# A change to a kernel

A Trainium2 kernel in Tile for eight cores. Each change is traced through the code before it is run; then its result is given, and at the end why.

## The inputs

From the reference program:

~~~python
D_MODEL = 1024
BATCH = 1
SEQ = 512
DEPTH = 2
N_ATT_HEADS = 8
HEAD_DIM = 64
ATT_W = N_ATT_HEADS * HEAD_DIM
N_IDX_HEADS = 4
IDX_DIM = HEAD_DIM
INDEX_TOPK_MAX = 256
Q_BLOCK = 128
D_SSM = D_MODEL
SSM_HEAD_DIM = 64
N_SSM_HEADS = D_SSM // SSM_HEAD_DIM
N_GROUPS = 2
D_STATE = 128
CONV_K = 4
CHUNK = 128
CONV_CH = D_SSM + 2 * N_GROUPS * D_STATE
ROPE_THETA = 10000.0
EPS = 1e-6
NEG = -1e30
IN_SIZES = (ATT_W, HEAD_DIM, HEAD_DIM, ATT_W,
            N_IDX_HEADS * IDX_DIM, IDX_DIM, N_IDX_HEADS,
            D_SSM, CONV_CH, N_SSM_HEADS,
            D_MODEL, D_MODEL)
N_IN = sum(IN_SIZES)
kernel_name = 'hybrid_dsa_ssd_gated_merge_adaln'
_drawn_inputs = setup_float32
def setup_float32(seed: int = 0) -> dict:
    key = jax.random.key(0)
    ks = jax.random.split(key, 16)
    f32 = jnp.float32
    x = jax.random.normal(ks[0], (BATCH, SEQ, D_MODEL), f32)
    c = jax.random.normal(ks[1], (BATCH, D_MODEL), f32)
    w_ada = jax.random.normal(ks[2], (DEPTH, D_MODEL, 3 * D_MODEL), f32) * (0.5 * D_MODEL ** -0.5)
    b_ada = jax.random.normal(ks[3], (DEPTH, 3 * D_MODEL), f32) * 0.02
    norm_g = 1.0 + 0.05 * jax.random.normal(ks[4], (DEPTH, D_MODEL), f32)
    w_in = jax.random.normal(ks[5], (DEPTH, D_MODEL, N_IN), f32) * D_MODEL ** -0.5
    conv_w = jax.random.normal(ks[6], (DEPTH, CONV_K, CONV_CH), f32) * CONV_K ** -0.5
    conv_b = jax.random.normal(ks[7], (DEPTH, CONV_CH), f32) * 0.02
    dt0 = jnp.exp(jax.random.uniform(ks[8], (DEPTH, N_SSM_HEADS), f32, math.log(1e-3), math.log(1e-1)))
    dt_bias = dt0 + jnp.log(-jnp.expm1(-dt0))
    a_log = jnp.log(jax.random.uniform(ks[9], (DEPTH, N_SSM_HEADS), f32, 1.0, 16.0))
    d_skip = 1.0 + 0.1 * jax.random.normal(ks[10], (DEPTH, N_SSM_HEADS), f32)
    ssm_norm_g = 1.0 + 0.05 * jax.random.normal(ks[11], (DEPTH, D_SSM), f32)
    w_branch_a = jax.random.normal(ks[12], (DEPTH, ATT_W, D_MODEL), f32) * ATT_W ** -0.5
    w_branch_s = jax.random.normal(ks[13], (DEPTH, D_SSM, D_MODEL), f32) * D_SSM ** -0.5
    w_out = jax.random.normal(ks[14], (DEPTH, D_MODEL, D_MODEL), f32) * D_MODEL ** -0.5
    final_g = 1.0 + 0.05 * jax.random.normal(ks[15], (D_MODEL,), f32)
    return {'x': x, 'c': c, 'w_ada': w_ada, 'b_ada': b_ada, 'norm_g': norm_g, 'w_in': w_in,
            'conv_w': conv_w, 'conv_b': conv_b, 'dt_bias': dt_bias, 'a_log': a_log, 'd_skip': d_skip,
            'ssm_norm_g': ssm_norm_g, 'w_branch_a': w_branch_a, 'w_branch_s': w_branch_s,
            'w_out': w_out, 'final_g': final_g}
def setup_float32(seed=0):
    import zlib
    import numpy as np
    out = dict(_drawn_inputs(seed))
    spreads = {}
    factors = {'b_ada': 2.943, 'norm_g': 3.164, 'conv_b': 8.0, 'd_skip': 3.542, 'ssm_norm_g': 4.864}
    for name, (base, spread) in spreads.items():
        noise = np.random.default_rng([zlib.crc32(name.encode()), seed]).standard_normal(out[name].shape)
        drawn = base * np.exp(spread * noise) if base else spread * noise
        out[name] = __import__('jax').numpy.asarray(drawn.astype(out[name].dtype))
    for name, factor in factors.items():
        out[name] = (out[name] * factor).astype(out[name].dtype)
    return out
def setup_inputs():
    return {k: jnp.asarray(v).astype(jnp.bfloat16) for k, v in setup_float32(0).items()}
~~~

## The kernel

This version passes the check below. Parts that the changes do not touch are left out, as marked.

~~~python
import numpy as np
import ml_dtypes
from concourse import mybir, bass
A = mybir.AluOpType
F = mybir.ActivationFunctionType
AX = mybir.AxisListType
BF = mybir.dt.bfloat16
F32 = mybir.dt.float32
F32R = mybir.dt.float32r
G8 = [list(range(8))]
def input_shard_spec():
    s = ("core_a", "core_b", "hbm")
    return {"x": (None, s, None), "w_ada": (None, None, s)}
def _tables():
    L, hd = 512, 64
    inv = 10000.0 ** (-np.arange(0, hd, 2, dtype=np.float32) / hd)
    ang = np.arange(L, dtype=np.float32)[:, None] * inv.astype(np.float32)[None, :]
    ang = np.concatenate([ang, ang], -1)
    cos, sin = np.cos(ang), np.sin(ang)
    sgn = np.concatenate([-np.ones(32), np.ones(32)]).astype(np.float32)
    rope = np.stack([cos, sin * sgn[None]], 1).astype(np.float32)
    ropeT = np.stack([cos.T, (sin * sgn[None]).T], 1)
# ... lines 23 to 31 left out
def kernel(tc, ins, outs):
    nc = tc.nc
    V, S, T, P, SY = nc.vector, nc.scalar, nc.tensor, nc.gpsimd, nc.sync
# ... lines 35 to 46 left out
    with ExitStack() as es:
# ... lines 48 to 50 left out
        pc = es.enter_context(tc.psum_pool(name="pc", bufs=4))
        pss = es.enter_context(tc.psum_pool(name="ps", bufs=4))
        es.enter_context(tc.manual_schedule(engines={mybir.EngineType.SP, mybir.EngineType.PE, mybir.EngineType.DVE, mybir.EngineType.Activation, mybir.EngineType.Pool}))
        def cps(name):
            return pc.tile([128, 512], F32, name=name, tag="c")
        def sps(name):
            return pss.tile([128, 512], F32, name=name, tag="s")
        def exchange(stream, *items):
            with tc.collective(replica_groups=G8, shared_outs=[d for d, *_ in items], sems=len(items), stream=stream) as cc:
                for i, (d, s_, kind, pat) in enumerate(items):
                    cc.remote_dma_broadcast_einops(d, s_, remote_sem=cc.sems[i], **{kind: pat})
                for i, (d, *_) in enumerate(items):
                    cc.wait_inc(cc.sems[i], 16, acquire=[d])
        AG = ("repeat", "R p f -> S p R f")
        A2A = ("rearrange", "R p (S f) -> S p R f")
        def load(dst, src, step):
            for k in range(0, dst.shape[1], step):
                SY.dma_start(out=dst[:, k:k + step], in_=src[:, k:k + step])
        def kp(src):
            return src.rearrange("(k p) n -> p k n", p=128)
        stg = cp.tile([72, 128], BF, name="stg")
        stb = cp.tile([48, 128], BF, name="stb")
        brow = cp.tile([1, 2, 3, 128], BF, name="brow")
        cst = cp.tile([128, 5, 128], BF, name="cst")
        warm = cp.tile([1, 8], F32, name="warm")
# ... lines 76 to 78 left out
        S.dma_start(out=cst[:, 0], in_=cst_d[:, 0, :])
        wada = [wp.tile([128, 8, 384], BF, name=f"wada{l}", tag="wo1", bufs=1) for l in range(2)]
        load(wada[0], kp(ins["w_ada"][0]), 4)
        xr = ap.tile([64, 1024], BF, name="xr", tag="fc", bufs=5)
        S.dma_start(out=xr[:], in_=ins["x"][0])
        identf_t = cp.tile([128, 128], F32, name="identf")
        S.dma_start(out=stg[8:24, :], in_=ins["norm_g"].rearrange("l (k p) -> (l k) p", p=128))
        S.dma_start(out=stg[24:72, :], in_=ins["b_ada"].rearrange("l (k p) -> (l k) p", p=128))
        S.dma_start(out=identf_t[:], in_=idf_d[:, :])
        S.dma_start(out=cst[:, 1:5], in_=cst_d[:, 1:5, :])
        grp = pid // 4
        offs = [pid * 128, 1024 + grp * 128, 1280 + grp * 128]
        hp = cp.tile([128, 3, 2, 2], BF, name="hp")
        rope = cp.tile([64, 2, 64], F32, name="rope")
        causal = cp.tile([128, 256], F32, name="causal")
        ropeT = cp.tile([64, 2, 512], F32, name="ropeT")
        W = [{}, {}]
        def load_loc(l, halves=(0, 1)):
            w = W[l]
            wl = kp(w_in[l])
            if 0 in halves:
                w["loc"] = wp.tile([128, 8, 468], BF, name="wloc", tag="wloc", bufs=1)
            for kh in halves:
                ks = slice(kh * 4, kh * 4 + 4)
                for c0, c1, o in ((0, 324, 1152), (324, 452, 512), (452, 468, 4036)):
                    SY.dma_start(out=w["loc"][:, ks, c0:c1], in_=wl[:, ks, o:o + c1 - c0])
        def load_bc(l):
            W[l]["bc"] = wp.tile([128, 8, 512], BF, name="wbc", tag="wbc", bufs=1)
            load(W[l]["bc"], kp(w_in[l])[:, :, 3524:4036], 4)
        def load_col(l, a, b):
            if a == 0:
                W[l]["col"] = wp.tile([128, 8, 640], BF, name="wcol", tag="wcol", bufs=1)
            for c0, o, n in [(0, 2500 + pid * 128, 128), (128, 1476 + pid * 128, 128), (256, pid * 64, 64), (320, 640 + pid * 64, 64),
                             (384, 4052 + pid * 128, 128), (512, 5076 + pid * 128, 128)][a:b]:
                load(W[l]["col"][:, :, c0:c0 + n], kp(w_in[l])[:, :, bass.ds(o, n)], 8 if l == 0 else 4)
        gscr = cp.tile([1, 8], F32, name="gscr")
        gscb = cp.tile([1, 8], BF, name="gscb")
        def gate_on(apx):
            SY.dma_start(out=gscr[0:1, 0:1] if apx.dtype == F32 else gscb[0:1, 0:2], in_=apx)
        def load_out(l, nm):
# ... lines 119 to 121 left out
            if nm == "o":
                ts = [ap.tile([128, 4, 1024], BF, name="wo0", tag="hall1"), wp.tile([128, 4, 1024], BF, name="wo1", tag="wo1", bufs=1)]
            else:
                ts = [wp.tile([128, nk, 1024], BF, name="w" + nm, tag="w" + nm, bufs=1)]
# ... lines 126 to 134 left out
        identf = identf_t[:]
        identb = cst[:, 0, :]
        u1b, t2b, negdup = cst[:, 1, :], cst[:, 2, :], cst[:, 3, :]
        onesf_t = cp.tile([128, 128], F32, name="onesf")
        P.memset(onesf_t[:], 1.0)
        onesf = onesf_t[:]
        maskz = cp.tile([128, 2, 256], BF, name="maskz")
        P.memset(maskz[:], 0.0)
        wz = maskz[:].rearrange("p a b -> p (a b)")
        zrow = cp.tile([1, 128], BF, name="zrow")
        V.memset(zrow[:], 0.0)
        onesb = cp.tile([1, 512], BF, name="onesb")
        V.memset(onesb[:], 1.0)
        def trans(dst_ps, src, ident):
            T.transpose(dst_ps, src, ident)
        pT = pc.tile([128, 128], BF, name="pT", tag="c")
        trans(pT[:, 0:8], stg[0:8, :], identb[0:8, 0:8])
        cT = cp.tile([128, 8], F32, name="cT")
        V.tensor_copy(cT[:], pT[:, 0:8])
        th = cp.tile([128, 8], F32, name="th")
        S.activation(th[:], cT[:], F.Tanh, scale=0.5)
        sc = cp.tile([128, 8], F32, name="sc")
        sqr = ap.tile([64, 1024], BF, name="sqr", tag="fc", bufs=5)
        ssq0 = cp.tile([64, 1], F32, name="ssq0")
# ... lines 159 to 161 left out
        schl = cp.tile([128, 8, 2], BF, name="schl")
        V.tensor_copy(schl[:, :, 0], sc[:])
        V.tensor_tensor(schl[:, :, 1], sc[:], schl[:, :, 0], A.subtract)
        xT_ps = pc.tile([128, 8, 64], BF, name="xT_ps", tag="c")
        for k in range(8):
            trans(xT_ps[:, k], xr[:, k * 128:(k + 1) * 128], identb[0:64, 0:64])
        xT = ap.tile([128, 8, 64], F32, name="xT", tag="xT", bufs=2)
        V.tensor_copy(xT[:], xT_ps[:])
        prB = cp.tile([128, 48], F32, name="prB")
        hpf = cp.tile([128, 3, 2, 2], F32, name="hpf")
        Dc = cp.tile([128, 2], F32, name="Dc")
        browh = cp.tile([1, 2, 3, 128], BF, name="browh")
        mhalf = cp.tile([128, 1], F32, name="mhalf")
        V.memset(mhalf[:], -0.5)
        def rs_bcast(ms_of, n, width, name):
            ms = ap.tile([64, width], F32, name=name + "ms", tag="ms")
            V.tensor_scalar(ms[:], ms_of, 1.0 / n, 1e-6, A.mult, A.add)
            rs = ap.tile([64, width], F32, name=name + "rs", tag="rs")
            P.tensor_tensor(rs[:], ms[:], mhalf[0:64, :].to_broadcast([64, width]), A.pow)
            return rs
        def bcast_rows(rs, width, name, mk=cps):
            rb = mk(name + "rb")
            for j in range(width):
                T.matmul(rb[:, j * 64:(j + 1) * 64], lhsT=rs[:, j:j + 1].to_broadcast([64, 128]), rhs=identf[0:64, 0:64], start=True, stop=True)
            return rb
        def warmup(n):
            wps = cps("wps")
            for _ in range(n):
                T.matmul(wps[:], lhsT=wz[:, 0:128], rhs=wz[:], start=True, stop=True)
        moda = []
        def small_loads():
            for i in range(3):
                SY.dma_start(out=stb[24 + i * 8:32 + i * 8, :], in_=conv_w.rearrange("l t c -> (l t) c")[:, bass.ds(offs[i], 128)])
                SY.dma_start(out=brow[0:1, :, i, :], in_=conv_b[:, bass.ds(offs[i], 128)].unsqueeze(0))
            for i, n in enumerate(("dt_bias", "a_log", "d_skip")):
                SY.dma_start(out=hp[:, i], in_=ins[n][:, bass.ds(pid * 2, 2)].unsqueeze(0).to_broadcast([128, 2, 2]))
            SY.dma_start(out=stb[0:16, :], in_=ins["ssm_norm_g"].rearrange("l (k p) -> (l k) p", p=128))
            SY.dma_start(out=stb[16:24, :], in_=ins["final_g"].rearrange("(k p) -> k p", p=128))
        def modulation(l):
            mps = pss.tile([128, 6], F32, name="mps", tag="s")
            for m in range(3):
                for k in range(8):
                    T.matmul(mps[:, m * 2:m * 2 + 2], lhsT=wada[l][:, k, m * 128:(m + 1) * 128], rhs=schl[:, k, :], start=(k == 0), stop=(k == 7))
            modl = cp.tile([128, 3], F32, name=f"modl{l}")
            V.tensor_reduce(modl[:], mps[:].rearrange("p (a b) -> p a b", b=2), axis=AX.X, op=A.add)
            if l == 0:
                gate_on(modl[0:1, 0:1])
            ma = cp.tile([128, 8, 3], F32, name=f"moda{l}")
            exchange("m", (ma[:], modl[:], *AG))
            moda.append(ma)
# ... lines 212 to 214 left out
        prT_ps = pc.tile([128, 72], BF, name="prT_ps", tag="c")
        trans(prT_ps[:], stg[:], identb[0:72, 0:72])
        prT = cp.tile([128, 72], F32, name="prT")
# ... lines 218 to 220 left out
        xh = ap.tile([128, 8, 64], F32, name="xh", tag="fc", bufs=5)
# ... lines 222 to 225 left out
        for hf in range(2):
# ... lines 227 to 229 left out
        mod = cp.tile([128, 2, 24], F32, name="mod")
        A1 = cp.tile([128, 2, 8], F32, name="A1")
        gate = cp.tile([128, 2, 8], F32, name="gate")
        def mod_finish(l):
            V.tensor_tensor(mod[:, l].rearrange("p (r m) -> p r m", m=3), moda[l][:],
                            prT[:, 24 + 24 * l:48 + 24 * l].rearrange("p (r m) -> p r m", m=3), A.add)
            V.scalar_tensor_tensor(A1[:, l], mod[:, l, 8:16], 1.0, prT[:, 8 + 8 * l:16 + 8 * l], A.add, A.mult)
            V.tensor_scalar(gate[:, l], mod[:, l, 16:24], 0.5, None, A.mult)
        def late_params():
            ps_ = pc.tile([128, 48], BF, name="prB_ps", tag="c")
            trans(ps_[:], stb[:], identb[0:48, 0:48])
            V.tensor_copy(hpf[:], hp[:])
            S.activation(hpf[:, 1], hpf[:, 1], F.Exp)
            V.tensor_copy(Dc[0:64, :], hpf[0:64, 2, :, 0])
            V.tensor_copy(Dc[64:128, :], hpf[64:128, 2, :, 1])
            V.tensor_scalar(browh[:], brow[:], 0.5, None, A.mult)
            V.tensor_scalar(hpf[:, 1], hpf[:, 1], -1.0, None, A.mult)
            prps.append(ps_)
        prps = []
        def late_params2():
            V.tensor_copy(prB[:, 0:24], prps[0][:, 0:24])
            V.tensor_scalar(prB[:, 24:48], prps[0][:, 24:48], 0.5, None, A.mult)
        def bc(apx):
            return apx.unsqueeze(2).to_broadcast([128, apx.shape[1], 64])
        def rowsum(dst, sq, ks):
            for k in ks:
                T.matmul(dst, lhsT=sq[:, k], rhs=onesf[:, 0:1] if sq.dtype == F32 else t2b[:, 127:128], start=(k == ks[0]), stop=(k == ks[-1]))
        def split_hl(src, dst):
            V.tensor_copy(dst[:, 0], src)
            V.tensor_tensor(dst[:, 1], src, dst[:, 0], A.subtract)
        def projT(ps_of, wt, cs, ks, rhs, np_, first=0, last=None):
            last = last or (lambda c, k: k == ks[-1])
            for c in cs:
                for k in ks:
                    T.matmul(ps_of(c), lhsT=wt(k, c * 128), rhs=rhs[:, 0:np_, k, :], start=(k == first), stop=last(c, k))
        dgs = {}
        def build_dg(l, i):
            dg = ap.tile([128, 4, 128], F32R if l == 0 else BF, name="dg", tag="dg", bufs=3)
            col = 24 + i * 8 + l * 4
            for t in range(4):
                if l == 0 and i != 2:
                    S.activation(dg[:, t], identf, F.Copy, scale=prB[:, col + t:col + t + 1])
                else:
                    P.tensor_scalar(dg[:, t], identf, prB[:, col + t:col + t + 1], None, A.mult)
            dgs[i] = dg
        xsum = [None]
        xdz = []
        TK = [[9, 4, 8, 1, 3, 0, 0, 0, 0], [3, 5, 8, 1, 3, 1, 1, 1, 1]]
        rs0 = None
        for l in range(2):
            hp_prec = l == 0
            AD = F32 if hp_prec else BF
            SD = F32R if hp_prec else BF
            npass = 2 if hp_prec else 1
            PW = 64 * npass
            w = W[l]
            hl = ap.tile([128, 2, 8, 64], BF, name="hl", tag="hl")
            if l == 0:
                h = ap.tile([128, 8, 64], F32, name="h", tag="fc", bufs=5)
                hli = ap.tile([128, 8, 2, 64], BF, name="hli", tag="fs", bufs=4)
# ... lines 290 to 299 left out
            else:
# ... lines 301 to 304 left out
                Q2 = ap.tile([2, 468], F32, name="Q2")
                S.activation(Q2[:], Qp[0:2, 0:468], F.Copy)
                ko = (4, 5, 6, 7, 0, 1, 2, 3)
                for k in ko:
                    if k == 1:
                        rb = bcast_rows(rs1, 1, "n1")
                    T.matmul(loc[:, 0:468], lhsT=hli[:, k].rearrange("p i f -> p (i f)"), rhs=w["loc"][:, k], start=(k == ko[0]), stop=(k == ko[-1]))
                Qs = cps("Qs")
                T.matmul(Qs[0:64, 0:468], lhsT=onesf[0:2, 0:64], rhs=Q2[:], start=True, stop=True)
                rbs = ap.tile([128, 64], F32, name="rbs", tag="rd")
# ... lines 315 to 318 left out
            hall = [ap.tile([128, 8, 8, 64], BF, name=f"hall{i}", tag=f"hall{i}") for i in range(npass)]
# ... lines 320 to 323 left out
            xz = ap.tile([128, 4, 2, 128], SD, name="xdz", tag="xdz")
# ... lines 325 to 331 left out
            def bcproj(cs):
                projT(lambda c: bcp[:, c * PW:(c + 1) * PW], lambda k, c0: w["bc"][:, k, c0:c0 + 128], cs, range(8), hl, npass)
            ll = ap.tile([64, 468], F32, name="ll", tag="fs", bufs=4)
            for c0, c1 in ((0, 320), (320, 468)):
                S.activation(ll[:, c0:c1], loc[64:128, c0:c1], F.Copy)
            def llsum(cs):
                V.tensor_tensor(ll[:, cs], ll[:, cs], loc[0:64, cs], A.add)
                if l == 1:
                    V.scalar_tensor_tensor(ll[:, cs], ll[:, cs], rs1[:], Qs[0:64, cs], A.mult, A.add)
            llsum(slice(0, 320))
            if l == 1:
                bcproj(range(4))
            def rope_rows(dst, src, nh, tag):
                s3 = src.rearrange("p (h d) -> p h d", d=64)
                B = ap.tile([64, nh, 64], F32, name="ropeB", tag=tag)
                V.tensor_tensor(dst, s3, rope[:, 0:1, :].to_broadcast([64, nh, 64]), A.mult)
                V.tensor_tensor(B[:, :, 0:32], s3[:, :, 32:64], rope[:, 1:2, 0:32].to_broadcast([64, nh, 32]), A.mult)
                V.tensor_tensor(B[:, :, 32:64], s3[:, :, 0:32], rope[:, 1:2, 32:64].to_broadcast([64, nh, 32]), A.mult)
                V.tensor_tensor(dst, dst, B[:], A.add)
            qk = ap.tile([64, 6, 64], F32, name="qk", tag="qk")
            rope_rows(qk[:, 0:5], ll[:, 0:320], 5, "ropeB5")
            V.tensor_copy(qk[:, 5], qk[:, 4])
            llsum(slice(320, 468))
            warmup(6)
            tp = cps("tp")
            trans(tp[:, 0:64], qk[:, 4:6].rearrange("p a b -> p (a b)"), identf[0:64, 0:64])
            trans(tp[:, 64:128], qk[:, 0:2].rearrange("p a b -> p (a b)"), identf[0:64, 0:64])
            trans(tp[:, 128:192], qk[:, 2:4].rearrange("p a b -> p (a b)"), identf[0:64, 0:64])
            def cmm(pp, i, ps, ks=range(8)):
                for k in ks:
                    T.matmul(pp[:], lhsT=w["col"][:, k, i * 128:(i + 1) * 128], rhs=hall[ps][:, :, k, :], start=(k == 0 and ps == 0), stop=(k == 7 and ps == npass - 1))
            def cproj(i, pp):
                for ps in range(npass):
                    cmm(pp, i, ps)
                return pp
            xsp = sps("xsp")
            if l == 1:
                warmup(1)
            cmm(xsp, 0, 0)
            wi = ap.tile([128, 4], F32, name="wi", tag="wi")
            dtl = ap.tile([128, 16], F32, name="dtl", tag="dtl")
            kvs = ap.tile([128, 128], AD, name="kvs", tag="kvs")
# ... lines 374 to 377 left out
            for hf in range(2):
                hs = slice(hf * 64, hf * 64 + 64)
                S.activation(kvs[hs, 64:128], ll[:, 388:452], F.Copy)
            kr = ap.tile([64, 2, 64], F32, name="kr", tag="kr")
            kiT = ap.tile([128, 64], F32, name="kiT", tag="kiT")
            V.tensor_copy(kiT[:], tp[:, 0:64])
            rope_rows(kr[:, 0:1], ll[:, 324:388], 1, "ropeB1")
            V.tensor_copy(kr[:, 1], kr[:, 0])
            qiT = ap.tile([128, 2, 64], F32, name="qiT", tag="qiT")
            V.tensor_copy(qiT[:].rearrange("p a b -> p (a b)"), tp[:, 64:192])
            kia = ap.tile([128, 8, 64], F32, name="kia", tag="kia")
            dta = ap.tile([128, 8, 2], F32, name="dta", tag="dta")
# ... lines 390 to 397 left out
            kva = ap.tile([128, 8, 128], AD, name="kva", tag="kva")
# ... lines 399 to 401 left out
            bcl = ap.tile([128, 256], AD, name="bcl", tag="bcl")
            bca = ap.tile([128, 8, 256], AD, name="bca", tag="big")
# ... lines 404 to 410 left out
            else:
                exchange("ki", *kix, bcx)
                gate_on(kva[0:1, 0, 0:2])
                for nm in "sao":
                    load_out(1, nm)
            def convin(i, src):
                xp = ap.tile([128, 515], SD, name=f"xp{i}", tag="xp", bufs=2)
                V.memset(xp[:, 0:3].bitcast(F32) if hp_prec else xp[:, 0:3], 0.0)
                S.activation(xp[:, 3:515] if i == 0 else xp[:, 3:515].rearrange("p (r f) -> p r f", f=64), src, F.Copy)
                return xp
            def conv(i, xp, odt):
                dg = dgs[i]
                cv = sps(f"cv{i}")
                for t in range(4):
                    T.matmul(cv[:], lhsT=dg[:, t], rhs=xp[:, t:t + 512], start=(t == 0), stop=False)
                T.matmul(cv[:], lhsT=browh[0:1, l, i], rhs=onesb[0:1, :], start=False, stop=True)
                tt = ap.tile([128, 512], F32, name="tt", tag="fs", bufs=4)
                S.activation(tt[:], cv[:], F.Tanh)
                o = ap.tile([128, 512], odt, name=f"cvo{i}", tag=f"cvo{i}")
                V.scalar_tensor_tensor(o[:], tt[:], 1.0, cv[:], A.add, A.mult)
                return o
# ... lines 432 to 437 left out
            if l == 0:
                bcproj(range(4))
                warmup(4)
                cmm(xsp, 0, 1)
            rl = []
            for b in range(2):
                r = ap.tile([128, 2, 256], F32, name="relu", tag="relu", bufs=2)
# ... lines 445 to 451 left out
            for hh in (0, 2, 1, 3):
                ns = ap.tile([128, 256], F32, name="score", tag="score", bufs=2)
# ... lines 454 to 458 left out
            if l == 0:
                late_params()
            if l == 0:
                gate_on(kvs[0:1, 0:1])
                load_col(0, 2, 3)
                load_col(0, 3, 4)
                gate_on(bcl[0:1, 0:1])
                SY.dma_start(out=ropeT[:], in_=ropeT_d[:, :, :])
                load_col(0, 1, 2)
# ... lines 468 to 471 left out
            ml = ap.tile([128, 128], F32, name="ml", tag="ml")
            tk = [score, 0]
            def topk(n):
                for _ in range(n):
                    i = tk[1] // 2
                    if tk[1] >= 31:
                        return
                    if tk[1] % 2 == 0:
                        V.max(ml[:, i * 8:i * 8 + 8], tk[0][:])
                    else:
                        nx = ap.tile([128, 256], F32, name="work", tag="work", bufs=2)
                        V.match_replace(nx[:], ml[:, i * 8:i * 8 + 8], tk[0][:], -3e38)
                        tk[0] = nx
                    tk[1] += 1
            tks = iter(TK[l])
            def topseg():
                topk(next(tks))
            dx = ap.tile([128, 4, 2], F32, name="dx", tag="dx")
# ... lines 490 to 492 left out
            da = ap.tile([128, 4, 2], F32, name="da", tag="da")
# ... lines 494 to 496 left out
            dw = ap.tile([128, 4, 2], F32, name="dw", tag="dw")
            V.tensor_scalar(dw[:], da[:], 2.0, None, A.add)
            V.reciprocal(dw[:], dw[:])
            dy = ap.tile([128, 4, 2], F32, name="dy", tag="dy")
            V.scalar_tensor_tensor(dy[:], da[:], 2.0, dw[:], A.mult, A.mult)
            for _ in range(2):
                ey = ap.tile([128, 4, 2], F32, name="ey", tag="ey")
                S.activation(ey[:], dy[:], F.Exp, scale=-1.0)
                topk(1)
                V.scalar_tensor_tensor(ey[:], da[:], 1.0, ey[:], A.add, A.mult)
                V.scalar_tensor_tensor(dy[:], ey[:], -1.0, dy[:], A.add, A.add)
            if l == 0:
                late_params2()
                for i in range(3):
                    build_dg(0, i)
            xp0 = convin(0, xsp[:])
            dt = ap.tile([128, 4, 2], F32, name="dt", tag="dt")
            V.scalar_tensor_tensor(dt[:], dx[:], 0.0, dy[:], A.max, A.add)
            adt = ap.tile([128, 4, 2], F32, name="adt", tag="adt")
            topk(1)
            V.tensor_tensor(adt[:], dt[:], hpf[:, 1, l].unsqueeze(1).to_broadcast([128, 4, 2]), A.mult)
            ahl = ap.tile([128, 2, 4, 2], BF, name="ahl", tag="ahl")
# ... lines 519 to 521 left out
            qp = cps("qp")
            cproj(2, qp)
            nap = cps("nap")
            for i in range(2):
                T.matmul(nap[:, 0:8], lhsT=t2b, rhs=ahl[:, i].rearrange("p c h -> p (c h)"), start=(i == 0), stop=(i == 1))
            T.matmul(nap[:, 8:16], lhsT=onesf, rhs=adt[:].rearrange("p c h -> p (c h)"), start=True, stop=True)
            qs = ap.tile([128, 512], BF, name="qs", tag="qs")
            tga = ap.tile([64, 512], F32, name="tga", tag="fs", bufs=4)
            S.activation(tga[:], qp[64:128, :], F.Tanh, scale=0.5)
            gsr = ap.tile([64, 512], AD, name="gsr", tag="mr", bufs=4)
            V.scalar_tensor_tensor(gsr[:], tga[:], 1.0, qp[64:128, :], A.add, A.mult)
            rot = ap.tile([64, 512], F32, name="rot", tag="fs", bufs=4)
            for hf in range(2):
                S.activation(rot[hf * 32:hf * 32 + 32, :], qp[32 - hf * 32:64 - hf * 32, :], F.Copy)
            q1 = ap.tile([64, 512], F32, name="q1", tag="fs", bufs=4)
            S.activation(q1[:], qp[0:64, :], F.Copy)
            nacs = ap.tile([128, 4, 2], F32, name="nacs", tag="nacs")
            V.tensor_scalar(nacs[:].rearrange("p c h -> p (c h)"), nap[:, 0:8], -1.0, None, A.mult)
            cd = ap.tile([128, 4, 2], F32, name="cd", tag="cd")
# ... lines 541 to 544 left out
            qall = ap.tile([128, 8, 64], BF, name="qall", tag="qall")
            gar = ap.tile([64, 8, 64], AD, name="gar", tag="gar")
# ... lines 547 to 550 left out
            E = []
            for hh in range(2):
                sg = cps("sg")
                e = ap.tile([128, 4, 128], F32, name="E", tag="ex", bufs=4)
# ... lines 555 to 570 left out
            def maskcalc():
                topk(31)
                mlB = ap.tile([64, 128], F32, name="mlB", tag="mlB")
                V.tensor_copy(mlB[:], ml[64:128, ::-1])
                V.tensor_tensor(mlB[:], mlB[:], ml[0:64, :], A.max)
                Tm = ap.tile([64, 1], F32, name="Tm", tag="Tm")
                V.tensor_reduce(Tm[:], mlB[:], axis=AX.X, op=A.min)
                Td = ap.tile([128, 1], F32, name="Td", tag="Td")
                for hf in range(2):
                    V.tensor_scalar(Td[hf * 64:hf * 64 + 64], Tm[:], -1e29, None, A.max)
                for hf in range(2):
                    V.tensor_scalar(maskz[hf * 64:hf * 64 + 64, hf], score[hf * 64:hf * 64 + 64], Td[hf * 64:hf * 64 + 64], None, A.is_lt)
            def masks():
                for g in range(4):
                    T.matmul(lgs[g][:], lhsT=negdup, rhs=maskz[:].rearrange("p a b -> p (a b)"), start=False, stop=True)
# ... lines 586 to 596 left out
            btp = pss.tile([128, 512], F32 if hp_prec else BF, name="btp", tag="s")
# ... lines 598 to 607 left out
            tt = ap.tile([128, 512], F32, name="tt", tag="fs", bufs=4)
            zc = ap.tile([128, 512], F32, name="zc", tag="fs", bufs=4)
# ... lines 610 to 612 left out
            cbs = ap.tile([128, 512], F32, name="cbs", tag="fs", bufs=4)
            S.activation(cbs[:], cb[:], F.Copy)
            bk = ap.tile([128, 3, 128], BF, name="bk", tag="bk")
            S.activation(bk[:].rearrange("p c n -> p (c n)"), btp[:, 0:384], F.Copy)
            X = ap.tile([128, 512], F32, name="X", tag="ex", bufs=4)
# ... lines 618 to 622 left out
            M = []
            for hh in range(2):
                m = ap.tile([128, 4, 128], SD, name="M", tag="mr", bufs=4)
# ... lines 626 to 628 left out
            sz = ap.tile([128, 512], F32, name="sz", tag="sz")
            if l == 1:
                P.tensor_tensor(sz[:], tt[:], zc[:], A.mult)
            xd2 = ap.tile([128, 4, 128], BF, name="xd2", tag="xd2")
# ... lines 633 to 641 left out
            def lgqk(g):
                lg = cps(f"lg{g}")
                for i in range(npass):
                    T.matmul(lg[:], lhsT=qall[:, 2 * g:2 * g + 2, :].rearrange("p a b -> p (a b)"), rhs=kall[i], start=(i == 0), stop=False)
                lgs.append(lg)
            glt = {}
            def glproj(i, passes):
                if i not in glt:
                    glt[i] = (ap.tile([128, 512], AD, name=f"tg{i}", tag="mr", bufs=4), sps(f"gp{i}"))
                for ps in passes:
                    cmm(glt[i][1], 3 + i, ps)
            def gltanh(i):
                S.activation(glt[i][0][:], glt[i][1][:], F.Tanh, scale=0.5)
# ... lines 655 to 672 left out
            for c in range(3):
                pn = ap.tile([128, 128], SD, name="pv", tag="pv", bufs=3)
# ... lines 675 to 691 left out
            y1 = ap.tile([128, 512], F32, name="y1", tag="fs", bufs=4)
# ... lines 693 to 696 left out
            yx = ap.tile([128, 384], F32, name="yx", tag="fs", bufs=4)
# ... lines 698 to 701 left out
            y2 = ap.tile([128, 512], F32, name="y2", tag="y2")
            V.scalar_tensor_tensor(y2[:], y1[:], 0.5, sz[:], A.mult, A.mult)
            yg = ap.tile([128, 8, 64], F32, name="yg", tag="yg")
# ... lines 705 to 714 left out
            gts = ap.tile([128, 2, 8, 64], AD, name="gts", tag="big")
            vv = ap.tile([128, 4, 64], AD, name="vv", tag="vv")
            sga = ap.tile([128, 4, 64], AD, name="sga", tag="sga")
# ... lines 718 to 722 left out
            yn = ap.tile([128, 8, 64], F32, name="yn", tag="fs", bufs=4)
            P.tensor_tensor(yn[:], yg[:], bc(prB[:, 8 * l:8 + 8 * l]), A.mult)
            pr, sms = [], []
            def softmax1(g):
                mx = ap.tile([128, 1], F32, name="mx", tag="mx", bufs=2)
                V.reduce_max(mx[:], lgs[g][:], axis=AX.X)
                V.tensor_scalar(mx[:], mx[:], -0.125, None, A.mult)
                p = ap.tile([128, 512], AD, name="p", tag="ex", bufs=4)
                sm = ap.tile([128, 1], F32, name="sm", tag="sm", bufs=2)
                S.activation(p[:], lgs[g][:], F.Exp, bias=mx[:], scale=0.125, accum_out=sm[:])
                pr.append(p)
                sms.append(sm)
            def softmax2(g):
                rc = ap.tile([128, 1], F32, name="rc", tag="rc", bufs=2)
                V.reciprocal(rc[:], sms[g][:])
                V.tensor_scalar(pr[g][:], pr[g][:], rc[:], None, A.mult)
            m2 = ap.tile([128, 512], F32, name="m2", tag="y2")
            def yspart(hf):
                ysp = sps("ysp")
                projT(lambda c: ysp[:, (c - hf * 4) * PW:(c - hf * 4 + 1) * PW], w["s"], range(hf * 4, hf * 4 + 4), range(8), ynhl, npass)
                pv4 = ysp[:, 0:4 * PW].rearrange("p (c i f) -> p c i f", i=npass, f=64)
                src = pv4[:, :, 0]
                if npass == 2:
                    t_ = ap.tile([128, 4, 64], F32, name="gtmp", tag="fs", bufs=4)
                    S.activation(t_[:], pv4[:, :, 0], F.Copy)
                    V.tensor_tensor(t_[:], t_[:], pv4[:, :, 1], A.add)
                    src = t_[:]
                V.scalar_tensor_tensor(m2[:, hf * 256:hf * 256 + 256].rearrange("p (c f) -> p c f", f=64), gts[:, 1, hf * 4:hf * 4 + 4], 1.0, src, A.add, A.mult)
            og = ap.tile([128, 4, 64], F32, name="og", tag="og")
            oghl = ap.tile([128, 2, 4, 64], BF, name="oghl", tag="oghl")
            pts, ptps = [], []
            def ptrans(g):
                ptp = pc.tile([128, 512], AD, name="ptp", tag="c")
                for t in range(4):
                    trans(ptp[:, t * 128:(t + 1) * 128], pr[g][:, t * 128:(t + 1) * 128], idl)
                ptps.append(ptp)
            def ptcopy(g):
                pt = ap.tile([128, 512], AD, name="pt", tag="mr", bufs=4)
                if g % 2:
                    V.tensor_copy(pt[:], ptps[g][:])
                else:
                    S.activation(pt[:], ptps[g][:], F.Copy)
                pts.append(pt)
            def pvmul(g):
                gl = slice(g * 128, g * 128 + 128)
                for t in range(4):
                    T.matmul(op[:, gl], lhsT=vv[:, t], rhs=pts[g][:, t * 128:(t + 1) * 128], start=(t == 0), stop=(t == 3))
            def ogate(gs):
                for e in range(2):
                    es_ = slice(e * 64, e * 64 + 64)
                    V.scalar_tensor_tensor(og[es_, gs], op[:].rearrange("p (g e f) -> p g e f", e=2, f=64)[:, gs, e], 0.5, sga[es_, gs], A.mult, A.mult)
                V.tensor_copy(oghl[:, 0, gs], og[:, gs])
                if npass == 2:
                    V.tensor_tensor(oghl[:, 1, gs], og[:, gs], oghl[:, 0, gs], A.subtract)
            ynhl = ap.tile([128, 2, 8, 64], BF, name="ynhl", tag="ynhl")
            def ynorm():
                yb = bcast_rows(yrs, 2, f"y{l}", sps)
                ybs = ap.tile([128, 128], F32, name="ybs", tag="work", bufs=2)
                S.activation(ybs[:], yb[:, 0:128], F.Copy)
                for g in range(2):
                    gs = slice(g * 4, g * 4 + 4)
                    P.tensor_tensor(yn[:, gs], yn[:, gs], ybs[:, g * 64:g * 64 + 64].unsqueeze(1).to_broadcast([128, 4, 64]), A.mult)
            def ysplit():
                for g in range(2):
                    gs = slice(g * 4, g * 4 + 4)
                    S.activation(ynhl[:, 0, gs], yn[:, gs], F.Copy)
                    if npass == 2:
                        P.tensor_tensor(ynhl[:, 1, gs], yn[:, gs], ynhl[:, 0, gs], A.subtract)
# ... lines 791 to 793 left out
            ysq = ap.tile([128, 8, 64], AD, name="ysq", tag="fs", bufs=4)
            S.activation(ysq[:], yg[:], F.Square)
            yss = sps("yss")
# ... lines 797 to 801 left out
            for g in range(2):
                rowsum(yss[0:64, g:g + 1], ysq, range(g * 4, g * 4 + 4))
            yrs = rs_bcast(yss[0:64, 0:2], 512, 2, f"y{l}")
            if l == 0:
                gltanh(1)
# ... lines 807 to 813 left out
            ynorm()
# ... lines 815 to 821 left out
            if l == 0:
                glproj(0, range(npass))
                gltanh(0)
                exchange("g", (gts[:, 0], glt[0][0][:], *A2A))
            if l == 0:
                mod_finish(1)
                shl = ap.tile([128, 8, 2], BF, name="shl")
                split_hl(mod[:, 1, 0:8], shl[:].rearrange("p k i -> p i k"))
            op = pss.tile([64, 512], F32, name="op", tag="s")
# ... lines 831 to 849 left out
            mg = ap.tile([128, 8, 64], F32, name="mg", tag="fc", bufs=5)
            mghl = ap.tile([128, 2, 8, 64], BF, name="mghl", tag="mghl")
            xn = ap.tile([128, 8, 64], F32, name="xT", tag="xT", bufs=2)
            xsq = ap.tile([128, 8, 64], F32 if l == 0 else BF, name="xsq", tag="fc", bufs=5)
# ... lines 854 to 869 left out
            if l == 1:
                fh = ap.tile([128, 8, 64], F32, name="fh", tag="fc", bufs=5)
            def xoc(c):
                return xo[c // 4][:, (c % 4) * PW:(c % 4 + 1) * PW]
            if l == 0:
                Qp = cps("Qp")
                def qmm(a, b):
                    for k in range(a, b):
                        T.matmul(Qp[0:2, 0:468], lhsT=shl[:, k], rhs=W[1]["loc"][:, k], start=(k == 0), stop=(k == 7))
# ... lines 879 to 881 left out
            def xo3(hf):
                return xo[hf][:, 0:4 * PW].rearrange("p (c i f) -> p c i f", i=npass, f=64)
            ksl = [slice(0, 4), slice(4, 8)]
            xus = [ap.tile([128, 4, 64], F32, name=f"xu{hf}", tag="fs", bufs=4) for hf in range(2)]
            if l == 0:
                xts = [ap.tile([128, 4, 64], F32, name=f"xt{hf}", tag="fs", bufs=4) for hf in range(2)]
                for hf in range(2):
                    S.activation(xts[hf][:], xo3(hf)[:, :, 0], F.Copy)
            for hf in range(2):
                src = xo3(hf)[:, :, 0]
                if l == 0:
                    V.tensor_tensor(xts[hf][:], xts[hf][:], xo3(hf)[:, :, 1], A.add)
                    src = xts[hf][:]
                V.tensor_tensor(xus[hf][:], src, bc(gate[:, l, ksl[hf]]), A.mult)
                (V if hf else P).tensor_tensor(xn[:, ksl[hf]], xus[hf][:], xT[:, ksl[hf]], A.add)
                S.activation(xsq[:, ksl[hf]], xn[:, ksl[hf]], F.Square)
            xsum[0] = xs2[0:64, 0:1]
            xT = xn
            if l == 0:
                xh = ap.tile([128, 8, 64], F32, name="xh", tag="fc", bufs=5)
                hli = ap.tile([128, 8, 2, 64], BF, name="hli", tag="fs", bufs=4)
                for hf in (0, 1):
                    (V if hf else P).tensor_tensor(xh[:, ksl[hf]], xn[:, ksl[hf]], bc(A1[:, 1, ksl[hf]]), A.mult)
                S.activation(hli[:, ksl[0], 0], xh[:, ksl[0]], F.Copy)
                V.tensor_copy(hli[:, ksl[1], 0], xh[:, ksl[1]])
                V.tensor_tensor(hli[:, ksl[1], 1], xh[:, ksl[1]], hli[:, ksl[1], 0], A.subtract)
                V.tensor_tensor(hli[:, ksl[0], 1], xh[:, ksl[0]], hli[:, ksl[0], 0], A.subtract)
# ... lines 909 to 918 left out
        for half in range(2):
            cols = slice(half * 512, half * 512 + 512)
            orow = ap.tile([64, 512], BF, name="orow", tag="relu", bufs=2)
# ... lines 922 to 925 left out
            oall = ap.tile([64, 8, 512], BF, name="oall", tag=f"hall{half}")
# ... lines 927 to 929 left out
~~~

## The check

Each version is built for the chip and then run in the instruction-level simulator with its race detector on. The run must end, and the outputs must be finite and agree with the reference within bounds. A version can fail by a data race, a semaphore race, a deadlock, NaN or inf, wrong values, a read of memory that it has not written, or a refusal by the build. The simulator fills memory that was never written with NaN and refuses most reads of bytes that still belong to an earlier tile. Tile gives a tile its slot at its first write; tiles of one tag take their slots in the order in which the code first writes them, while other ready work may be reordered; a deadlock over slots is found when the kernel is built.

## Change 1, to the kernel above

~~~diff
--- before.py
+++ after.py
@@ -236,19 +236,19 @@
             V.scalar_tensor_tensor(A1[:, l], mod[:, l, 8:16], 1.0, prT[:, 8 + 8 * l:16 + 8 * l], A.add, A.mult)
             V.tensor_scalar(gate[:, l], mod[:, l, 16:24], 0.5, None, A.mult)
         def late_params():
-            ps_ = pc.tile([128, 48], BF, name="prB_ps", tag="c")
+            ps_ = pss.tile([128, 48], BF, name="prB_ps", tag="s")
             trans(ps_[:], stb[:], identb[0:48, 0:48])
+            prps.append(ps_)
+        prps = []
+        def late_params2():
+            V.tensor_scalar(prB[:, 24:48], prps[0][:, 24:48], 0.5, None, A.mult)
+            V.tensor_copy(prB[:, 0:24], prps[0][:, 0:24])
             V.tensor_copy(hpf[:], hp[:])
             S.activation(hpf[:, 1], hpf[:, 1], F.Exp)
             V.tensor_copy(Dc[0:64, :], hpf[0:64, 2, :, 0])
             V.tensor_copy(Dc[64:128, :], hpf[64:128, 2, :, 1])
             V.tensor_scalar(browh[:], brow[:], 0.5, None, A.mult)
             V.tensor_scalar(hpf[:, 1], hpf[:, 1], -1.0, None, A.mult)
-            prps.append(ps_)
-        prps = []
-        def late_params2():
-            V.tensor_copy(prB[:, 0:24], prps[0][:, 0:24])
-            V.tensor_scalar(prB[:, 24:48], prps[0][:, 24:48], 0.5, None, A.mult)
         def bc(apx):
             return apx.unsqueeze(2).to_broadcast([128, apx.shape[1], 64])
         def rowsum(dst, sq, ks):
@@ -267,7 +267,7 @@
             dg = ap.tile([128, 4, 128], F32R if l == 0 else BF, name="dg", tag="dg", bufs=3)
             col = 24 + i * 8 + l * 4
             for t in range(4):
-                if l == 0 and i != 2:
+                if l == 0 and i == 1:
                     S.activation(dg[:, t], identf, F.Copy, scale=prB[:, col + t:col + t + 1])
                 else:
                     P.tensor_scalar(dg[:, t], identf, prB[:, col + t:col + t + 1], None, A.mult)
@@ -304,9 +304,9 @@
                 rs1 = rs_bcast(xsum[0], 1024, 1, "n1")
                 Q2 = ap.tile([2, 468], F32, name="Q2")
                 S.activation(Q2[:], Qp[0:2, 0:468], F.Copy)
-                ko = (4, 5, 6, 7, 0, 1, 2, 3)
+                ko = range(8)
                 for k in ko:
-                    if k == 1:
+                    if k == 5:
                         rb = bcast_rows(rs1, 1, "n1")
                     T.matmul(loc[:, 0:468], lhsT=hli[:, k].rearrange("p i f -> p (i f)"), rhs=w["loc"][:, k], start=(k == ko[0]), stop=(k == ko[-1]))
                 Qs = cps("Qs")
@@ -332,13 +332,13 @@
             def bcproj(cs):
                 projT(lambda c: bcp[:, c * PW:(c + 1) * PW], lambda k, c0: w["bc"][:, k, c0:c0 + 128], cs, range(8), hl, npass)
             ll = ap.tile([64, 468], F32, name="ll", tag="fs", bufs=4)
-            for c0, c1 in ((0, 320), (320, 468)):
+            for c0, c1 in ((256, 468), (0, 256)):
                 S.activation(ll[:, c0:c1], loc[64:128, c0:c1], F.Copy)
             def llsum(cs):
                 V.tensor_tensor(ll[:, cs], ll[:, cs], loc[0:64, cs], A.add)
                 if l == 1:
                     V.scalar_tensor_tensor(ll[:, cs], ll[:, cs], rs1[:], Qs[0:64, cs], A.mult, A.add)
-            llsum(slice(0, 320))
+            llsum(slice(256, 468))
             if l == 1:
                 bcproj(range(4))
             def rope_rows(dst, src, nh, tag):
@@ -348,13 +348,23 @@
                 V.tensor_tensor(B[:, :, 0:32], s3[:, :, 32:64], rope[:, 1:2, 0:32].to_broadcast([64, nh, 32]), A.mult)
                 V.tensor_tensor(B[:, :, 32:64], s3[:, :, 0:32], rope[:, 1:2, 32:64].to_broadcast([64, nh, 32]), A.mult)
                 V.tensor_tensor(dst, dst, B[:], A.add)
+            def rope_dup(dst, src, tag):
+                Aa = ap.tile([64, 64], F32, name="ropeA", tag="ropeA1")
+                B = ap.tile([64, 64], F32, name="ropeB", tag=tag)
+                V.tensor_tensor(Aa[:], src, rope[:, 0, :], A.mult)
+                V.tensor_tensor(B[:, 0:32], src[:, 32:64], rope[:, 1, 0:32], A.mult)
+                V.tensor_tensor(B[:, 32:64], src[:, 0:32], rope[:, 1, 32:64], A.mult)
+                V.tensor_tensor(dst, Aa[:].unsqueeze(1).to_broadcast([64, 2, 64]), B[:].unsqueeze(1).to_broadcast([64, 2, 64]), A.add)
             qk = ap.tile([64, 6, 64], F32, name="qk", tag="qk")
-            rope_rows(qk[:, 0:5], ll[:, 0:320], 5, "ropeB5")
-            V.tensor_copy(qk[:, 5], qk[:, 4])
-            llsum(slice(320, 468))
-            warmup(6)
+            rope_dup(qk[:, 4:6], ll[:, 256:320], "ropeB1")
+            warmup(4 if l == 0 else 3)
+            tk_ps = sps("tk")
+            trans(tk_ps[:, 0:64], qk[:, 4:6].rearrange("p a b -> p (a b)"), identf[0:64, 0:64])
+            kiT = ap.tile([128, 64], F32, name="kiT", tag="kiT")
+            S.activation(kiT[:], tk_ps[:, 0:64], F.Copy)
+            llsum(slice(0, 256))
+            rope_rows(qk[:, 0:4], ll[:, 0:256], 4, "ropeB5")
             tp = cps("tp")
-            trans(tp[:, 0:64], qk[:, 4:6].rearrange("p a b -> p (a b)"), identf[0:64, 0:64])
             trans(tp[:, 64:128], qk[:, 0:2].rearrange("p a b -> p (a b)"), identf[0:64, 0:64])
             trans(tp[:, 128:192], qk[:, 2:4].rearrange("p a b -> p (a b)"), identf[0:64, 0:64])
             def cmm(pp, i, ps, ks=range(8)):
@@ -365,9 +375,7 @@
                     cmm(pp, i, ps)
                 return pp
             xsp = sps("xsp")
-            if l == 1:
-                warmup(1)
-            cmm(xsp, 0, 0)
+            cmm(xsp, 0, 0, range(8 if l == 0 else 4))
             wi = ap.tile([128, 4], F32, name="wi", tag="wi")
             dtl = ap.tile([128, 16], F32, name="dtl", tag="dtl")
             kvs = ap.tile([128, 128], AD, name="kvs", tag="kvs")
@@ -379,10 +387,7 @@
                 hs = slice(hf * 64, hf * 64 + 64)
                 S.activation(kvs[hs, 64:128], ll[:, 388:452], F.Copy)
             kr = ap.tile([64, 2, 64], F32, name="kr", tag="kr")
-            kiT = ap.tile([128, 64], F32, name="kiT", tag="kiT")
-            V.tensor_copy(kiT[:], tp[:, 0:64])
-            rope_rows(kr[:, 0:1], ll[:, 324:388], 1, "ropeB1")
-            V.tensor_copy(kr[:, 1], kr[:, 0])
+            rope_dup(kr[:], ll[:, 324:388], "ropeB1")
             qiT = ap.tile([128, 2, 64], F32, name="qiT", tag="qiT")
             V.tensor_copy(qiT[:].rearrange("p a b -> p (a b)"), tp[:, 64:192])
             kia = ap.tile([128, 8, 64], F32, name="kia", tag="kia")
@@ -408,6 +413,9 @@
             if l == 0:
                 exchange("ki", *kix)
                 exchange("h", hx[1])
+                gate_on(kvs[0:1, 0:1])
+                load_col(0, 2, 3)
+                load_col(0, 3, 4)
             else:
                 exchange("ki", *kix, bcx)
                 gate_on(kva[0:1, 0, 0:2])
@@ -437,8 +445,12 @@
                                  rhs=kia[b * 64:b * 64 + 64, hf * 4:hf * 4 + 4].rearrange("p r f -> p (r f)"), start=True, stop=True)
             if l == 0:
                 bcproj(range(4))
-                warmup(4)
+                qp = cps("qp")
+                cmm(qp, 2, 0)
+                late_params()
                 cmm(xsp, 0, 1)
+            else:
+                cmm(xsp, 0, 0, range(4, 8))
             rl = []
             for b in range(2):
                 r = ap.tile([128, 2, 256], F32, name="relu", tag="relu", bufs=2)
@@ -457,11 +469,10 @@
                 V.tensor_tensor(b3, b3, b4[:, :, 1], A.add)
                 exchange("ki", bcx)
             if l == 0:
-                late_params()
-            if l == 0:
-                gate_on(kvs[0:1, 0:1])
-                load_col(0, 2, 3)
-                load_col(0, 3, 4)
+                late_params2()
+                for i in range(3):
+                    build_dg(0, i)
+            if l == 0:
                 gate_on(bcl[0:1, 0:1])
                 SY.dma_start(out=ropeT[:], in_=ropeT_d[:, :, :])
                 load_col(0, 1, 2)
@@ -505,10 +516,6 @@
                 topk(1)
                 V.scalar_tensor_tensor(ey[:], da[:], 1.0, ey[:], A.add, A.mult)
                 V.scalar_tensor_tensor(dy[:], ey[:], -1.0, dy[:], A.add, A.add)
-            if l == 0:
-                late_params2()
-                for i in range(3):
-                    build_dg(0, i)
             xp0 = convin(0, xsp[:])
             dt = ap.tile([128, 4, 2], F32, name="dt", tag="dt")
             V.scalar_tensor_tensor(dt[:], dx[:], 0.0, dy[:], A.max, A.add)
@@ -519,8 +526,11 @@
             topk(1)
             split_hl(adt[:], ahl[:])
             topseg()
-            qp = cps("qp")
-            cproj(2, qp)
+            if l == 0:
+                cmm(qp, 2, 1)
+            else:
+                qp = cps("qp")
+                cproj(2, qp)
             nap = cps("nap")
             for i in range(2):
                 T.matmul(nap[:, 0:8], lhsT=t2b, rhs=ahl[:, i].rearrange("p c h -> p (c h)"), start=(i == 0), stop=(i == 1))
@@ -799,8 +809,14 @@
             softmax2(0)
             if l == 1:
                 ptrans(0)
+            if l == 0:
+                ysr = ap.tile([128, 2, 64], F32, name="ysr", tag="og")
+                V.tensor_reduce(ysr[:], ysq[:].rearrange("p (g k) f -> p g f k", g=2), axis=AX.X, op=A.add)
             for g in range(2):
-                rowsum(yss[0:64, g:g + 1], ysq, range(g * 4, g * 4 + 4))
+                if l == 0:
+                    rowsum(yss[0:64, g:g + 1], ysr, [g])
+                else:
+                    rowsum(yss[0:64, g:g + 1], ysq, range(g * 4, g * 4 + 4))
             yrs = rs_bcast(yss[0:64, 0:2], 512, 2, f"y{l}")
             if l == 0:
                 gltanh(1)
@@ -811,6 +827,8 @@
                 exchange("g", (gts[:, 0], glt[0][0][:], *A2A))
             softmax1(2)
             softmax2(1)
+            if l == 0:
+                glproj(0, (0,))
             ynorm()
             ptrans(1)
             ptcopy(0)
@@ -820,7 +838,7 @@
             ptcopy(1)
             softmax2(3)
             if l == 0:
-                glproj(0, range(npass))
+                glproj(0, (1,))
                 gltanh(0)
                 exchange("g", (gts[:, 0], glt[0][0][:], *A2A))
             if l == 0:
@@ -893,19 +911,20 @@
                     V.tensor_tensor(xts[hf][:], xts[hf][:], xo3(hf)[:, :, 1], A.add)
                     src = xts[hf][:]
                 V.tensor_tensor(xus[hf][:], src, bc(gate[:, l, ksl[hf]]), A.mult)
-                (V if hf else P).tensor_tensor(xn[:, ksl[hf]], xus[hf][:], xT[:, ksl[hf]], A.add)
+                (V if hf or l == 0 else P).tensor_tensor(xn[:, ksl[hf]], xus[hf][:], xT[:, ksl[hf]], A.add)
                 S.activation(xsq[:, ksl[hf]], xn[:, ksl[hf]], F.Square)
+                if l == 0 and hf == 0:
+                    xh = ap.tile([128, 8, 64], F32, name="xh", tag="fc", bufs=5)
+                    hli = ap.tile([128, 8, 2, 64], BF, name="hli", tag="hli")
+                    P.tensor_tensor(xh[:, 0:4], xn[:, 0:4], bc(A1[:, 1, 0:4]), A.mult)
+                    S.activation(hli[:, 0:4, 0], xh[:, 0:4], F.Copy)
+                    P.tensor_tensor(hli[:, 0:4, 1], xh[:, 0:4], hli[:, 0:4, 0], A.subtract)
             xsum[0] = xs2[0:64, 0:1]
             xT = xn
             if l == 0:
-                xh = ap.tile([128, 8, 64], F32, name="xh", tag="fc", bufs=5)
-                hli = ap.tile([128, 8, 2, 64], BF, name="hli", tag="fs", bufs=4)
-                for hf in (0, 1):
-                    (V if hf else P).tensor_tensor(xh[:, ksl[hf]], xn[:, ksl[hf]], bc(A1[:, 1, ksl[hf]]), A.mult)
-                S.activation(hli[:, ksl[0], 0], xh[:, ksl[0]], F.Copy)
-                V.tensor_copy(hli[:, ksl[1], 0], xh[:, ksl[1]])
-                V.tensor_tensor(hli[:, ksl[1], 1], xh[:, ksl[1]], hli[:, ksl[1], 0], A.subtract)
-                V.tensor_tensor(hli[:, ksl[0], 1], xh[:, ksl[0]], hli[:, ksl[0], 0], A.subtract)
+                V.tensor_tensor(xh[:, 4:8], xn[:, 4:8], bc(A1[:, 1, 4:8]), A.mult)
+                V.tensor_copy(hli[:, 4:8, 0], xh[:, 4:8])
+                V.tensor_tensor(hli[:, 4:8, 1], xh[:, 4:8], hli[:, 4:8, 0], A.subtract)
             else:
                 rowsum(xsum[0], xsq, range(8))
                 fps = [None, None]
~~~

### Trace

1. Diff in order.
   - `late_params` keeps only the transpose, now in tag "s". `late_params2` takes the `prB`, `hpf`, `Dc` and `browh` writes.
   - `build_dg` for l=0, i=0 moves from ScalarE to Pool.
   - `ko` becomes `range(8)`, with `rb` made at k==5.
   - `ll` is split at 256 instead of 320, upper part first.
   - `rope_dup` is new (tags "ropeA1", "ropeB1"). The key gets its own PSUM tile `tk_ps` (tag "s"), and `kiT` is copied by ScalarE.
   - `xsp` is split 0..3 / 4..7 in layer 1.
   - Column loads 2 and 3 move up. `qp` pass 0 moves up in layer 0.
   - The `late_params2` and `build_dg` calls move up.
   - `ysr` (tag "og") pre-reduces `ysq`; `glproj(0)` is split in two.
   - The first half of `xh`/`hli` moves into the hf loop, and `hli` gets tag "hli".

2. Parameters: is anything read before its new write? The transpose fills `ps_[128,48]`, and `late_params2` reads columns 0:24 and 24:48 of it, so all 48 are covered. `prps` is defined before either call. In layer 0 the order is `late_params()`, `late_params2()`, then `build_dg`; `col` is 24, 32, 40 plus t, all inside `prB[:,24:48]`. The printed readers `hpf[:,1,l]` in `adt` and `browh` in `conv` come later. The Exp on ScalarE lies between the VectorE copy and the multiply by -1 of the same bytes; Tile tracks these dependencies. The call of `small_loads` is left out, so its position relative to the earlier transpose is not shown.

3. `build_dg`: is Pool legal here? Operands are `identf`, a `prB` column and `dg`, all SBUF. The Trainium skill's PSUM page bars Pool only from PSUM. Three tiles are written into bufs=3, so i=0,1,2 each have a slot.

4. `ko=range(8)`: `ko[0]`=0 starts and `ko[-1]`=7 stops. `rb` was made before the sixth matmul (k==1 in the old order) and is again before the sixth (k==5). It has its own tile, so its start does not touch the open group in `loc`.

5. `ll`: the columns copied are 256:468 then 0:256, together 468. `llsum(256:468)` runs before the key at 256:320, the second key at 324:388 and the values at 388:452; `llsum(0:256)` runs before `rope_rows(qk[:,0:4])`, which needs 4*64=256 columns. Each column is summed once. In layer 1 `Qs` is written before both calls.
   Could `loc`, held longer in tag "c", deadlock with `warmup` or `tp`? Its last read is VectorE's `llsum(0:256)`. That waits for ScalarE's copy of 0:256, which sits ahead of the `kiT` copy on ScalarE. The VectorE work before it is `rope_dup`, which reads no TensorE result of the warmup. TensorE may wait for VectorE, but VectorE does not wait back. No cycle.

6. `rope_dup`: `Aa` and `B` are [64,64]; B's halves 0:32 and 32:64 are both written. The output [64,2,64] takes two broadcast inputs of that shape, all starting at partition 0. It covers `qk[:,4:6]` and both rows of `kr`. The transpose of `qk[:,4:6]` viewed as [64,128] gives [128,64], written to `tk_ps[:,0:64]`; ScalarE reads exactly that. `tp[:,0:64]` is now unwritten, and the printed remaining reader takes 64:192, which both transposes fill. A second use of "ropeA1"/"ropeB1" comes after the first is consumed on VectorE. The name `tk_ps` does not collide with the later list `tk`.

7. `xsp`: layer 0 runs k 0..7 of pass 0 (start at k=0), then pass 1 with stop at its k=7. Layer 1 runs 0..3, then 4..7 in the `else`, with npass=1, so stop falls at k=7. The score matmuls between write other tiles; two live tiles do not share a bank, so the clearing of has_written bits described by the Trainium skill's PSUM page cannot reach this group.

8. `qp` in layer 0: are its weights there? `i=2` uses `w["col"]` columns 256:384; loads 2 and 3 write 256:320 and 320:384. Both are now issued after `exchange("h", hx[1])`, ahead of `cmm(qp,2,0)`. Their gate reads `kvs[0:1,0:1]`, F32 in layer 0 and matching `gscr`; the V half of `kvs` is printed earlier, while the lines producing this element are left out, ahead of the exchanges. The old gate further down is removed with its two loads, so nothing is loaded twice. `hall[0]` is already read by `xsp` pass 0.
   Groups: pass 0 starts at k=0, `cmm(qp,2,1)` has start False throughout and stop at k=7. Sixteen matmuls, one start, one stop. Layer 1 still uses `cproj`.

9. Does holding `qp` starve tag "c" (4 slots)? The removed `warmup(4)` took a "c" slot at this same point, and the removed `prB_ps` held one from just after until `late_params2`. `qp` now takes that place and lasts until its gate and rope copies. The next printed "c" tile is `nap`, written after `cmm(qp,2,1)`. Index score tiles are drained by the relu step, which needs no later matmul. In tag "s", `tk_ps` drains to `kiT`, and `prB_ps` drains in `late_params2` before the `cv` tiles. TensorE waiting on the loads for `qp` is waiting on SP, whose gate depends on earlier work. No circular wait appears.

10. `ysr`: the view "p g f k" reduces 4 k-values into [128,2,64], F32, in layer 0. `rowsum(..., ysr, [g])` gives lhsT [128,64], rhs `onesf[:,0:1]`, start and stop both true. The sum over 4*128=512 channels matches the mean divisor 512. The second group's start clears bits only; column 0 is complete and keeps its data. `og` is larger and first written in `ogate`, after `ysr` has been read, so sharing the tag is in order.

11. `glproj` split: `glt[0]` is made once; pass 0 starts, pass 1 stops, `gltanh(0)` follows. `gp0` now takes an "s" slot before `yb`. By then `gltanh(1)` has drained `gp1`, and `yss` drains through `rs_bcast`, which `yb` needs anyway. ScalarE's read of `gp0` is not required by `yb`. The loads of column group 4 are on left-out lines.

12. `xh`/`hli`: for hf=0, VectorE writes `xn[:,0:4]`, Pool multiplies into `xh[:,0:4]`, ScalarE rounds, Pool subtracts. After the loop, VectorE does 4:8. Both halves and both planes of `hli` are filled before layer 1 reads them. `A1[:,1]` comes from `mod_finish(1)`, earlier. `xsq` is still first written before `xh` in "fc". The new "hli" tile is 8*2*64*2=2048 bytes and "ropeA1" 256, while "ropeB5" loses 256. Net growth is about 2 KiB per buffer; the total cannot be formed.

13. Weighing: no fault was followed to a failure. The riskiest new access is early `cmm(qp,2,0)`, closed by the moved `load_col(0,2,3)` and `load_col(0,3,4)` and by start only at `k == 0 and ps == 0`. Remaining doubt is in left-out slot holders and SBUF space. The version is expected to pass.

Verdict before the run: it passes the check (chance of passing: 82 in 100).

### Result

The version passed the check.

## Why change 1 passed

A near version read memory that it had not written, or went out of bounds:

~~~text
concourse.bass_interp.WorkerFailure: Worker process crashed during simulation: 1 (exit code 1), 3 (exit code 1), 4 (exit code 1), 5 (exit code 1), 6 (exit code 1), 7 (exit code 1), 8 (exit code 1)
Worker 1 raised RuntimeError: Attempt to read data for sbuf tensor wcol_246 (id: 44) accessed memory that's uninitialized
(The other workers' errors are in this exception's `raised`, and on stderr.)
~~~

From that version to this one:

~~~diff
--- before.py
+++ after.py
@@ -414,4 +414,7 @@
                 exchange("ki", *kix)
                 exchange("h", hx[1])
+                gate_on(kvs[0:1, 0:1])
+                load_col(0, 2, 3)
+                load_col(0, 3, 4)
             else:
                 exchange("ki", *kix, bcx)
@@ -471,7 +474,4 @@
                     build_dg(0, i)
             if l == 0:
-                gate_on(kvs[0:1, 0:1])
-                load_col(0, 2, 3)
-                load_col(0, 3, 4)
                 gate_on(bcl[0:1, 0:1])
                 SY.dma_start(out=ropeT[:], in_=ropeT_d[:, :, :])
~~~

The riskiest edit was the early query projection in layer 0. `cmm(qp, 2, 0)` multiplies `w["col"][:, k, 256:384]`, and in layer 0 those columns are filled only by `load_col(0, 2, 3)` (256 to 319) and `load_col(0, 3, 4)` (320 to 383).

In this version both loads stand right after `exchange("h", hx[1])`, before `cmm(qp, 2, 0)` in the code. Tile therefore sees write, then read, and makes TensorE wait for the DMAs.

The near version left the two loads in the later `if l == 0:` block, after `build_dg`, hence after the matmul that reads their bytes. A dependency tracker that follows the code has no earlier write to wait for, so the read met unwritten bytes. Its message names `wcol_246` as uninitialized, which is the tile made in `load_col` with `name="wcol"`. The message names no instruction, but the two versions differ only in where the gate and the two loads stand, and `cmm(qp, 2, 0)` is the only printed read of columns 256 to 383 between those two places; `cmm(xsp, 0, 1)` reads columns 0 to 127.

The deciding rule comes from the code's order, with the check's rule on unwritten memory; the message confirms it.

On a chip. No chip run of this version is shown, and a pass in the simulator leaves that open.

The trace in hindsight. The forecast was right. Step 8 decided it: it matched column group 2 to the two loads and placed them ahead of `cmm(qp,2,0)`. Its count of sixteen matmuls with one start and one stop also recounts correctly.

Step 12 holds in "Net growth is about 2 KiB per buffer": "ropeB1" was already a [64, 1, 64] tile, "ropeA1" adds 256 bytes, "ropeB5" loses 256 and "hli" adds 2048, since the slots of "fs" that it left stay. The sum is 2048 bytes for each buffer; the pool's default buffer count is left out, so the total stays open, as the step said.

Steps 2, 8, 9 and 11 leaned on left-out lines. The pass settles SBUF space and the build-time slot deadlock.

To carry over. When a matmul on part of a weight tile is moved earlier, check that the DMAs which fill exactly those columns still come before it in the code; a load of other columns of the same tile does not cover it.
